# A change to a kernel

A Trainium2 kernel in raw Bass. Each change is traced through the code before it is run; then its result is given, and at the end why.

## The inputs

From the reference program:

~~~python
D_MODEL = 1024
BATCH = 1
SEQ = 512
DEPTH = 1
N_META = 16
POOL_WIDTH = D_MODEL // 2
POOL_WINDOWS = (2, 4, 8, 16)
POOL_GROUP = POOL_WIDTH // len(POOL_WINDOWS)
N_HEADS = 8
HEAD_DIM = 64
ATTN_WIDTH = N_HEADS * HEAD_DIM
Q_BLOCK = 128
RMS_EPS = 1e-6
IN_SIZES = (POOL_WIDTH, POOL_WIDTH, ATTN_WIDTH, ATTN_WIDTH, ATTN_WIDTH, ATTN_WIDTH, N_HEADS, D_MODEL, D_MODEL)
N_IN = 2 * POOL_WIDTH + 4 * ATTN_WIDTH + N_HEADS + 2 * D_MODEL
CHUNK = 64
TOKEN_BLOCK = 128
EPS = 1e-6
SB_HEADS = 8
SB_HEAD_DIM = 64
SB_WIDTH = SB_HEADS * SB_HEAD_DIM
MLA_HEADS = 8
MLA_NOPE_DIM = 64
MLA_ROPE_DIM = 32
MLA_QK_DIM = MLA_NOPE_DIM + MLA_ROPE_DIM
MLA_V_DIM = 64
MLA_Q_RANK = 384
MLA_KV_RANK = 256
MLA_WIDTH = MLA_HEADS * MLA_V_DIM
ROPE_THETA = 10000.0
MIX_WIDTH = SB_WIDTH + MLA_WIDTH
IN_SPLITS = (SB_WIDTH, 2 * SB_WIDTH, 3 * SB_WIDTH,
             3 * SB_WIDTH + MLA_Q_RANK,
             3 * SB_WIDTH + MLA_Q_RANK + MLA_KV_RANK)
PEER_HEADS = 8
PEER_N_KEYS = 128
def setup_inputs(seed=0):
    out = dict(first_inputs(seed))
    for name, value in second_inputs(seed + 1).items():
        if name != "x":
            out[name + "_2"] = value
    return out
def setup_inputs(seed=0):
    import zlib
    import numpy as np
    out = dict(_drawn_inputs(seed))
    spreads = {}
    factors = {'norm_g': 5.179,
     'attn_norm_2': 2.85,
     'cq_norm_2': 5.763,
     'ckv_norm_2': 3.749,
     'q_norm_2': 5.486,
     'k_norm_2': 6.265,
     'sb_out_norm_2': 5.436,
     'mla_out_norm_2': 5.411,
     'ffn_norm_2': 8.0,
     'peer_w_q_2': 5.318,
     'peer_sub_keys_2': 5.292,
     'peer_u_2': 5.856,
     'peer_v_2': 5.298}
    for name, (base, spread) in spreads.items():
        noise = np.random.default_rng([zlib.crc32(name.encode()), seed]).standard_normal(out[name].shape)
        drawn = base * np.exp(spread * noise) if base else spread * noise
        out[name] = __import__('jax').numpy.asarray(drawn.astype(out[name].dtype))
    for name, factor in factors.items():
        out[name] = (out[name] * factor).astype(out[name].dtype)
    return out
~~~

## The kernel

This version passes the check below. Parts that the changes do not touch are left out, as marked.

~~~python
from contextlib import ExitStack
from itertools import chain
import numpy as np
import concourse.bass as bass
from concourse import mybir
ALU = mybir.AluOpType
ACT = mybir.ActivationFunctionType
F32 = mybir.dt.float32
BF16 = mybir.dt.bfloat16
U32 = mybir.dt.uint32
I32 = mybir.dt.int32
AX = mybir.AxisListType.X
P = 128
D = 1024
# ... lines 15 to 19 left out
H = 8
# ... lines 21 to 28 left out
NK = 128
TOPK = 16
# ... lines 31 to 37 left out
TG = NT // G
W = TG * P
LG = META + W
SLOTS = 5
SW = 2048
UNITS = 129
EARLY_BUFS = 6
EARLY_CHUNKS = 16
LAG = 2
HALF = NK // 2
PICK = 8
BUILDS = TG * P // PICK
def build(nc, a, out):
    ctx = ExitStack()
    with ctx:
        def sb(name, shape, dt=F32):
            return ctx.enter_context(nc.sbuf_tensor("sb_" + name, shape, dt))
        def sem(name):
            return ctx.enter_context(nc.semaphore(name))
# ... lines 57 to 75 left out
        iota = sb("iota", [P, NK])
# ... lines 77 to 86 left out
        def cut(at, *shape):
# ... lines 88 to 92 left out
            elif len(shape) == 3:
# ... lines 94 to 166 left out
        dense_w = cut(tb, HALF, TG, P)
        after = tb + HALF * TG * P
        pick_a = cut(after, 2, PICK, HALF)
        rank_t = cut(after + 2 * PICK * HALF, 3 * TG, P)
        pick_j = [cut(skT_at + n * PICK * P, PICK, P) for n in range(2)]
        rank = cut(after, 2, TG * H * TOPK)
        rank_u = cut(after + 2 * TG * H * TOPK, 2, TG * H * TOPK).bitcast(U32)
        x2r = cut(tb, TG, D)
        ostage = cut(tb + TG * D, D)
        last_scores = (UNITS - 5) % SLOTS
        gathered = list(early)
        KEYS = range(len(gathered), len(gathered) + 2 * (first_at - keys_at) // D)
        gathered += [cut(keys_at + n * D, D) for n in range(len(KEYS))]
        RING = range(len(gathered), len(gathered) + (SLOTS - 1) * SW // D)
        for n in range(SLOTS):
            if n != last_scores:
                gathered += [wring[:, n, e * D:(e + 1) * D] for e in range(SW // D)]
        SCORES = range(len(gathered), len(gathered) + SW // D)
        gathered += [wring[:, last_scores, e * D:(e + 1) * D] for e in range(SW // D)]
        OVER = range(len(gathered), len(gathered) + (HALF * TG * P) // D - TG - 1)
        gathered += [cut(tb + (TG + 1 + n) * D, D) for n in range(len(OVER))]
        NB = len(gathered)
        GN, GP, GA2, GC, GKV, GSB, GML = 0, 8, 12, 20, 23, 25, 29
        w_landed = [sem(f"w_landed{i}") for i in range(SLOTS)]
        x_in = sem("x_in"); gain_in = sem("gain_in"); small_in = sem("small_in"); xres_in = sem("xres_in")
        grow_in = sem("grow_in"); consts = sem("consts"); pool_chain = sem("pool_chain")
        dense_done = sem("dense_done"); act_evac = sem("act_evac"); dve_evac = sem("dve_evac")
        act_chain = sem("act_chain"); dve_chain = sem("dve_chain")
        ss_done = sem("ss_done"); norm_rms = sem("norm_rms"); xn_done = sem("xn_done")
        tanh_done = sem("tanh_done"); pooled = sem("pooled"); decay_x = sem("decay_x")
        decay_ln = sem("decay_ln"); decay_done = sem("decay_done")
        s_done = sem("s_done"); max_done = sem("max_done"); exp_done = sem("exp_done")
        norm_done = sem("norm_done"); pT_done = sem("pT_done"); pT_copied = sem("pT_copied")
        pv_done = sem("pv_done"); y_done = sem("y_done"); merged_done = sem("merged_done")
        x1_done = sem("x1_done"); x1_ss = sem("x1_ss"); x1_rms = sem("x1_rms"); xn2_done = sem("xn2_done")
        rope_arg = sem("rope_arg"); trig_done = sem("trig_done")
        lat_ss = sem("lat_ss"); lat_rms = sem("lat_rms"); lat_norm = sem("lat_norm")
        row_sq = sem("row_sq"); rows_squared = sem("rows_squared"); row_rms = sem("row_rms")
        rope_done = sem("rope_done")
        osq_done = sem("osq_done"); og_done = sem("og_done"); oss_done = sem("oss_done")
        oms_done = sem("oms_done"); out_rms = sem("out_rms")
        s2_done = [sem("sb_scores"), sem("ml_scores")]; exp2_done = [sem("sb_exp"), sem("ml_exp")]
        ml_max = sem("ml_max"); ml_norm = sem("ml_norm")
        pT2_done = [sem("sb_pT"), sem("ml_pT")]; pT2_copied = [sem("sb_pT_copied"), sem("ml_pT_copied")]
        pv2_done = sem("pv2_done")
        z_abs = sem("z_abs"); sp_done = sem("sp_done"); zr_done = sem("zr_done")
        wo_done = sem("wo_done"); x2_added = sem("x2_added"); x2_sent = sem("x2_sent"); x2_back = sem("x2_back")
        p_ss = sem("p_ss"); p_rms = sem("p_rms"); p_xn = sem("p_xn"); prep_mm = sem("prep_mm")
        prep_evac = sem("prep_evac"); soft_in = sem("soft_in"); soft_exp = sem("soft_exp")
# ... lines 216 to 227 stand in the diff
            plan.append((bank, by))
        turn = [0]
        def ring(tag, by):
            group(tag, turn[0] % 8, by)
            turn[0] += 1
        evac_sem = {"A": act_evac, "V": dve_evac}
        def evac_count(tag):
            n = index[tag]
            by = plan[n][1]
            return evac_sem[by], sum(b == by for _, b in plan[:n + 1])
        def wait_evac(eng, tag):
            s, n = evac_count(tag)
            eng.wait_ge(s, n)
        def wait_group(eng, tag):
            eng.wait_ge(dense_done, index[tag] + 1)
        def bank(tag):
            return psum[:, plan[index[tag]][0], :]
        def wait_bank(pe, tag):
            n = index[tag]
            before = [m for m in range(n) if plan[m][0] == plan[n][0]]
            if before:
                by = plan[before[-1]][1]
                pe.wait_ge(evac_sem[by], sum(b == by for _, b in plan[:before[-1] + 1]))
        GATES = [(s, c) for s in range(2) for c in range(KC // 2)]
        before_attention, dense_a, dense_v = {}, {}, {}
        for g in range(G):
            for c in range(4):
                ring(f"hT{g}{c}", "AV"[c % 2])
            if g == 0:
                ring("hTm", "V")
            for c in range(2):
                ring(f"zp{g}{c}", "V")
            for c in range(2):
                ring(f"u{g}{c}", "A")
            if g == 0:
                ring("um", "V")
            for c in range(2):
                ring(f"k{g}{c}", "A")
            if g == 0:
                ring("km", "V")
            ring(f"f{g}", "V")
            if g == 0:
                ring("fm", "V")
# ... lines 271 to 314 left out
            dense_a[g] = sum(b == "A" for _, b in plan)
            dense_v[g] = sum(b == "V" for _, b in plan)
# ... lines 317 to 332 left out
        def dense(tag):
            return dense_done, index[tag] + 1
        for g in range(G):
            for name, c0, tag in (("zp", Z, f"zp{g}1"), ("u", U, "um" if g == 0 else f"u{g}1"),
                                  ("k", K, "km" if g == 0 else f"k{g}1"), ("q", Q, f"q{g}1"),
                                  ("v", V, "vm" if g == 0 else f"v{g}1"), ("za", ZA, f"za{g}1")):
                weight(f"{name}{g}", chunks(w_in[:, c0:c0 + 512]), 4, dense(tag))
            for s, g0 in enumerate((G0, G1)):
                for j in range(2):
                    weight(f"g{g}{s}{j}", chunks(w_in[:, g0 + 512 * j:g0 + 512 * j + 512]), 4,
                           dense(f"g{g}{s}{2 * j + 1}"))
            weight(f"wup0{g}", chunks(a["w_up_pool"][0]), 2, dense(f"up1{g}3"))
            weight(f"wup1{g}", chunks(a["w_up_attn"][0]), 2, dense(f"up1{g}3"))
            weight(f"wout{g}", chunks(a["w_out"][0]), 2, dense(f"y{g}11"))
            weight(f"cqkv{g}", chunks(w_in2[:, 1536:2208]), 3, dense(f"ckv{g}1"))
            weight(f"sq{g}", chunks(w_in2[:, 0:512]), 4, dense(f"sq{g}1"))
            weight(f"uq{g}", chunks(a["w_uq_2"][0]), 2, dense(f"uq{g}11"))
            weight(f"ukv{g}", chunks(a["w_ukv_2"][0]), 2, dense(f"ukv{g}11"))
            weight(f"sk{g}", chunks(w_in2[:, 512:1024]), 4, dense(f"sk{g}1"))
            weight(f"sv{g}", chunks(w_in2[:, 1024:1536]), 4, dense(f"sv{g}1"))
            if g == 0:
                weight("subk", a["peer_sub_keys_2"][0].rearrange("c h n d -> n (c h) d"), 16, dense("skT3"))
            for t in range(TG * g, TG * g + TG):
                for kind in range(2):
                    weight(f"wo{kind}{t}", chunks(a["w_o_2"][0][512 * kind:512 * kind + 512]), 2,
                           (wo_done, 4 * t + 3 + kind))
                for j in range(4):
                    weight(f"pq{j}{t}", chunks(a["peer_w_q_2"][0][:, 512 * j:512 * j + 512]), 4,
                           (prep_mm, NP * t + PREP.index(("q", j)) + 1))
        assert len(units) == UNITS
        def slot(n):
            src = units[n][0]
            c, w = src.shape[1], src.shape[2]
            return wring[:, n % SLOTS, 0:c * w].rearrange("p (c w) -> p c w", c=c)
        def wk(name, k):
            n, k0 = [(n, k0) for n, k0, hi in where[name] if k0 <= k < hi][0]
            return slot(n)[:, k - k0, :]
        def wait_weight(pe, name, k):
            for n, k0, _ in where[name]:
                if k == k0:
                    pe.wait_ge(w_landed[n % SLOTS], 16 * (n // SLOTS + 1))
        ATT = [(i, h) for i in range(NT) for h in range(H)]
        NA = TG * H
        def wo_bank(i, n):
            return (7, 4, 5, 6)[n] if i % TG == TG - 1 else 7
        def scores_of(t):
            if t % TG == 0:
                return sc
            if t < TG:
                return x1.rearrange("p a b -> p (a b)").rearrange("p (a b) -> p a b", b=P)
            return wring[:, last_scores, :].rearrange("p (a b) -> p a b", b=P)
        def sums_of(t):
            b = (0, 2, 6, 4)[t]
            return psum[:, b:b + 2, :]
        def prep_ps(t, n):
            return psum[:, (0, 2, 1, 3)[n % 4] if t % TG == TG - 1 else 7, :]
        def meta_ps(n, i):
            if i < NT - 1:
                return psum[0:META, 4 + n % 2, 3 * P:4 * P]
# ... lines 392 to 436 stand in the diff
            had[n] = seen.get(b)
            way = b, order_of_dmas[n][0] == "d"
            uses[way] = uses.get(way, 0) + 1
            count_of[n] = 16 * uses[way]
            seen[b] = n
        def wait_buffer(eng, n):
            b = buf(n)
            if had[n] is not None:
                kind, k, j = order_of_dmas[had[n]]
                if kind == "u":
                    eng.wait_ge(u_used, TOPK * k + j + 1)
                elif kind == "d":
                    eng.wait_ge(d_used, k + 1)
                else:
                    eng.wait_ge(vector_used if on_vector(k, j) else v_used, v_at[k, j] + 1)
            elif b in KEYS:
                eng.wait_ge(s2_done[0], NA * G)
                eng.wait_ge(s2_done[1], NA * G)
                eng.wait_ge(pv2_done, NA * G)
            elif b in RING:
                eng.wait_ge(prep_mm, NP * NT)
            elif b in SCORES:
                eng.wait_ge(prep_mm, NP * NT)
                eng.wait_ge(idx_ready, CHUNKS)
            elif b in OVER:
                eng.wait_ge(d_used, NK)
        block = ctx.enter_context(nc.Block())
        @block.sync
        def _(sp):
            for n, (src, _) in enumerate(units):
                if n >= SLOTS:
                    sp.wait_ge(*units[n - SLOTS][1])
                if n == 2:
# ... lines 470 to 480 stand in the diff
                sp.dma_start(x2r[:, t, :], out[0, t * P:(t + 1) * P, :]).then_inc(x2_back, 16)
            for t in range(NT):
                sp.wait_ge(acc_read, t + 1)
                sp.dma_start(out[0, t * P:(t + 1) * P, :], ostage[:]).then_inc(out_sent, 16)
            sp.wait_ge(out_sent, 16 * NT)
        @block.gpsimd
        def _(gp):
            count = [0]
            def link(ins):
                count[0] += 1
                ins.then_inc(pool_chain, 1)
                gp.wait_ge(pool_chain, count[0])
            nc.gpsimd.memset(ones[:], 1.0)
            nc.gpsimd.memset(eps[:], EPS)
            nc.gpsimd.memset(eye8[:], 0.0)
            nc.gpsimd.memset(masks[:], 0.0)
            for j in range(ROPE // 2):
                nc.gpsimd.memset(freq[:, j:j + 1], float(INV_FREQ[j]))
            nc.gpsimd.memset(identb[:], 0.0)
            link(nc.gpsimd.memset(ident[:], 0.0))
            for m in (ident, identb):
                nc.gpsimd.affine_select(out=m[:], in_=m[:], compare_op=ALU.not_equal, fill=1.0, base=0,
                                        pattern=[[-1, P]], channel_multiplier=1)
            nc.gpsimd.affine_select(out=eye8[:], in_=eye8[:], compare_op=ALU.not_equal, fill=1.0, base=0,
                                    pattern=[[-1, H]], channel_multiplier=1)
            for m in range(2):
                nc.gpsimd.affine_select(out=masks[:, m, :], in_=masks[:, m, :], compare_op=ALU.is_ge, fill=NEG,
                                        base=-m, pattern=[[-1, P]], channel_multiplier=1)
            nc.gpsimd.iota(iota[:], [[1, NK]], base=0, channel_multiplier=0,
                           allow_small_or_imprecise_dtypes=True)
            link(nc.gpsimd.memset(masks[0:64, 2, 64:P], NEG))
            gp.sem_inc(consts, 1)
            def column(at, n, src):
                gp.dma_start(gains[:, at:at + n], src.rearrange("(c p) -> p c", p=P),
                             allow_slow_non_contiguous=True).then_inc(small_in, 16)
            gp.dma_start(f_w[:], chunks(w_in[:, F:F + H]), allow_slow_non_contiguous=True).then_inc(small_in, 16)
            gp.dma_start(gains[0:H, 40:41], a["b_forget"].rearrange("a h -> h a"),
                         allow_slow_non_contiguous=True).then_inc(small_in, 16)
            gp.dma_start(poolw[:], a["pool_w"][0].rearrange("g c d -> c g d")).then_inc(small_in, 16)
            column(GP, 4, a["pool_scale"][0])
            gp.dma_start(gain_row[:], a["final_norm_g"].partition_broadcast(P)).then_inc(small_in, 16)
            column(GA2, 8, a["attn_norm_2"][0])
            column(GC, 3, a["cq_norm_2"][0])
# ... lines 524 to 530 left out
            for n in range(GATHERS):
                kind, k, j = order_of_dmas[n]
# ... lines 533 to 537 left out
                table = a["peer_u_2" if kind == "u" else "peer_v_2"][0]
                t, at_ = k // H, (k % H) * TOPK + j
                nc.gpsimd.indirect_dma_start(gathered[buf(n)], None, table,
                                             bass.IndirectOffsetOnAxis(ap=idx[:, t, at_:at_ + 1], axis=0))\
                    .then_inc(landed[buf(n)], 16)
        SMALL = 16 * 13
        @block.scalar
        def _(act):
# ... lines 546 to 672 left out
            def second_dense(g):
# ... lines 674 to 678 left out
                for t in range(TG):
# ... lines 680 to 686 left out
                    act.sem_inc(act_evac, 1)
# ... lines 688 to 693 left out
                    act.sem_inc(act_evac, 1)
# ... lines 695 to 741 left out
            def evac_prep(t, n):
# ... lines 743 to 745 left out
                if kind == "s":
# ... lines 747 to 749 left out
                    elif t == 2:
                        act.wait_ge(top_done, H)
                    dst = scores_of(t)[:, 4 * j:4 * j + 4, :]
                elif kind == "q":
# ... lines 754 to 863 left out
            def diagonals(k):
                t, c = divmod(k, H)
                act.wait_ge(coef_done, k + 1)
                for j in range(TOPK):
                    if on_vector(k, j):
                        continue
                    n, s = v_at[k, j], c * TOPK + j
                    if n >= 4:
                        act.wait_ge(v_used, n - 3)
                    nc.scalar.activation(diag[:, n % 4, :], ident[:], ACT.Copy, scale=coef[:, t, s:s + 1])\
                        .then_inc(diag_done, 1)
                    yield
            def scaled(b):
                t, at_ = divmod(b % BUILDS * PICK, P)
                act.wait_ge(pick_ones, b + 1)
                for n in range(PICK):
                    last = nc.scalar.activation(pick_a[:, b % 2, n, :], pick_a[:, b % 2, n, :], ACT.Copy,
                                                scale=rank_t[:, 2 * TG + t, at_ + n:at_ + n + 1])
                last.then_inc(pick_scaled, 1)
            def spread(b):
                half, q = divmod(b, BUILDS)
                t, at_ = divmod(q * PICK, P)
                act.wait_ge(pick_used, b + 1)
                if half and q == 0:
                    act.wait_ge(d_used, HALF)
                nc.scalar.copy(dense_w[:, :, t, at_:at_ + PICK],
                               psum[:, 4 + b % 2, :].rearrange("p (s i) -> p i s", s=PICK)).then_inc(spread_done, 1)
            act.wait_ge(rank_mm, 1)
            nc.scalar.copy(rank_t[:, 0:2 * TG, :], psum[:, 4, :].rearrange("p (a b) -> p a b", b=P))\
                .then_inc(rank_copied, 1)
            act.wait_ge(rank_mm, 2)
            nc.scalar.copy(rank_t[:, 2 * TG:3 * TG, :], psum[:, 5, 0:TG * P].rearrange("p (a b) -> p a b", b=P))\
                .then_inc(rank_copied, 1)
            act.wait_ge(rank_copied, 2)
            scaled(0)
            for b in range(BUILDS):
                if b + 1 < BUILDS:
                    scaled(b + 1)
                spread(b)
            k = TG * H
            for kind, m in SEQ:
                if kind == "b":
                    between = [diagonals(m_) for m_ in WITH_BUILD]
                    scaled(BUILDS)
                    for b in range(BUILDS):
                        next(between[0 if b < TOPK else 1])
                        if b + 1 < BUILDS:
                            scaled(BUILDS + b + 1)
                        spread(BUILDS + b)
                elif kind == "v" and m not in WITH_BUILD:
                    if m == CHUNKS - LAG:
                        exp_soft(CHUNKS - 1)
                        gelu(CHUNKS - 1, CHUNKS)
                    for _ in diagonals(m):
                        pass
                elif kind == "u":
                    for _ in range(2):
                        if k < m:
                            exp_soft(k)
                            gelu(k, k + 1)
                            k += 1
        @block.vector
        def _(dve):
            done = [0]
            count = [0]
            def link(ins):
                count[0] += 1
                ins.then_inc(dve_chain, 1)
                dve.wait_ge(dve_chain, count[0])
            def freed(ins, tag):
                done[0] += 1
                assert evac_count(tag) == (dve_evac, done[0]), tag
                ins.then_inc(dve_evac, 1)
            def refine(r, total, n=1):
                rows_, w = r.shape
                t0, t1 = newton[0:rows_, 0, 0:w], newton[0:rows_, 1, 0:w]
                link(nc.vector.scalar_tensor_tensor(t0, total, n * EPS, r, ALU.add, ALU.mult))
                link(nc.vector.scalar_tensor_tensor(t1, t0, -0.5 / n, r, ALU.mult, ALU.mult))
                link(nc.vector.scalar_tensor_tensor(r, t1, 1.5, r, ALU.add, ALU.mult))
            routed = [0] * NT
            dense_over = [False]
            early_over = [False]
            topped = [0]
            def prep_top(k):
                t, h = divmod(k, H)
                dve.wait_ge(prep_evac, NP * t + PREP.index(("s", h // 2)) + 1)
                scores = [scores_of(t)[:, 2 * h + half, :] for half in range(2)]
                for half in range(2):
                    last = nc.vector.max(tops[:, half, 0:8], scores[half])
                link(last)
                for half in range(2):
                    nc.vector.max_index(topi[:, half, 0:8], tops[:, half, 0:8], scores[half])
                yield
                for half in range(2):
                    last = nc.vector.match_replace(spare2[:, half, :], tops[:, half, 0:8], scores[half], BELOW)
                last.then_inc(top_done, 1)
                dve.wait_ge(top_done, k + 1)
                for half in range(2):
# ... lines 962 to 989 left out
                for half in range(2):
                    last = nc.vector.tensor_tensor(onehot[:, half], onehot[:, half], topif[:, half, :].unsqueeze(1)
                                                   .to_broadcast([P, TOPK, TOPK]), ALU.mult)
                link(last)
                yield
                link(nc.vector.tensor_reduce(idxf[:, 0:2, :].rearrange("p a b -> p (a b)"),
                                             onehot.rearrange("p a b c -> p (a b) c"), AX, ALU.add))
                link(nc.vector.scalar_tensor_tensor(idxf[:, 2, :], idxf[:, 0, :], float(NK), idxf[:, 1, :], ALU.mult,
                                                    ALU.add))
                nc.vector.tensor_copy(idx[:, t, cols], idxf[:, 2, :]).then_inc(idx_ready, 1)
                topped[0] += 1
                yield
            def dots(k):
                t, c = divmod(k, H)
                for j in range(TOPK):
                    n = place["u", k] + j
                    s = c * TOPK + j
                    dve.wait_ge(landed[buf(n)], count_of[n])
                    nc.vector.tensor_tensor_reduce(out=gathered[buf(n)], in0=gathered[buf(n)],
                                                   in1=xn[:, t % TG, :], scale=1.0, scalar=0.0, op0=ALU.mult,
                                                   op1=ALU.add, accum_out=coef[:, t, s:s + 1]).then_inc(u_used, 1)
                    yield
            def weigh(k):
                t, c = divmod(k, H)
                cols = slice(c * TOPK, (c + 1) * TOPK)
                dve.wait_ge(soft_exp, k + 1)
                link(nc.vector.reciprocal(pstat[:, 1, k:k + 1], pstat[:, 0, k:k + 1]))
                dve.wait_ge(gelu_done, k + 1)
                nc.vector.scalar_tensor_tensor(coef[:, t, cols], coef[:, t, cols], pstat[:, 1, k:k + 1],
                                               soft[:, t, cols], ALU.mult, ALU.mult).then_inc(coef_done, 1)
            def rows_of_tile(t):
                return x2r[:, t, :] if t < TG else x1[:, t % TG, :]
            def added(k):
                t, c = divmod(k, H)
                for j in range(TOPK):
                    if not on_vector(k, j):
                        continue
                    n = place["v", k] + j
                    s = c * TOPK + j
                    dve.wait_ge(coef_done, k + 1)
                    dve.wait_ge(landed[buf(n)], count_of[n])
                    if v_at[k, j]:
                        dve.wait_ge(vector_used, v_at[k, j])
# ... lines 1033 to 1041 stand in the diff
                if t:
                    dve.wait_ge(out_sent, 16 * t)
                rows_of = rows_of_tile(t)
                nc.vector.tensor_tensor(ostage[:], rows_of, sums_of(t).rearrange("p a b -> p (a b)"),
                                        ALU.add).then_inc(acc_read, 1)
            def experts():
                def tops_of(*ks):
                    for k in ks:
                        while k % H >= routed[k // H]:
                            yield
                        yield from prep_top(k)
                yield from tops_of(*range(H))
                yield from dots(0)
                for k in range(1, 1 + H // 2):
                    yield from tops_of(H + 2 * k - 2, H + 2 * k - 1)
                    yield from dots(k)
                for k in range(1 + H // 2, 2 * H):
                    yield from dots(k)
                split()
                early_over[0] = True
                yield from tops_of(2 * H, 2 * H + 1)
                while not dense_over[0]:
                    yield
                k_top, k_w = 2 * H + 4, 2 * H
                first_rows = dots(16)
                for _ in range(len(KEYS) + 4):
                    next(first_rows)
                yield from tops_of(18)
                third_rows = dots(18)
                between = chain(first_rows, dots(17), tops_of(19), third_rows)
                for b in range(BUILDS):
                    picks(b)
                    next(between)
                for _ in between:
                    pass
                for kind, k in SEQ:
                    if kind == "u":
                        if k not in WITH_FIRST + WITH_SECOND:
                            for _ in range(3):
                                if k_top < CHUNKS and k_top < k + 5:
                                    yield from tops_of(k_top)
                                    k_top += 1
                            yield from dots(k)
                        while k_w <= (CHUNKS - 1 if k == CHUNKS - 1 else k - LAG):
                            weigh(k_w)
                            k_w += 1
                    elif kind == "b":
# ... lines 1089 to 1095 stand in the diff
                            finish(k - 26)
                finish(NT - 1)
            def split():
                dve.wait_ge(u_used, LATE)
                both = idx[:, 0:TG, :].rearrange("p a b -> p (a b)")
                nc.vector.tensor_scalar(rank_u[:, 0, :], both, 7, None, ALU.logical_shift_right)
                link(nc.vector.tensor_scalar(rank_u[:, 1, :], both, NK - 1, None, ALU.bitwise_and))
                nc.vector.tensor_copy(rank[:], rank_u[:]).then_inc(rank_ready, 1)
            def picks(b):
                half, q = divmod(b, BUILDS)
                t, at_ = divmod(q * PICK, P)
                if b < 2:
                    dve.wait_ge(rank_copied, 2)
                else:
                    dve.wait_ge(pick_used, b - 1)
                first_, second_ = [rank_t[:, n * TG + t, at_:at_ + PICK].unsqueeze(2) for n in range(2)]
                nc.vector.tensor_tensor(pick_a[:, b % 2], first_.to_broadcast([P, PICK, HALF]),
                                        iota[:, HALF * half:HALF * (half + 1)].unsqueeze(1)
                                        .to_broadcast([P, PICK, HALF]), ALU.is_equal).then_inc(pick_ones, 1)
                nc.vector.tensor_tensor(pick_j[b % 2], second_.to_broadcast([P, PICK, NK]),
                                        iota[:].unsqueeze(1).to_broadcast([P, PICK, NK]), ALU.is_equal)\
                    .then_inc(pick_done, 1)
            stream = experts()
            def side(n):
                for _ in range(n):
                    next(stream, None)
            def first_norm(g):
                dve.wait_ge(x_in, 16 * (TG + 1) if g == 0 else 16 * (2 * TG + 1))
                dve.wait_ge(norm_rms, 1 if g == 0 else 3)
                refine(stat[:, 8 + TG * g:8 + TG * g + TG], stat[:, TG * g:TG * g + TG])
                for t in range(TG):
                    nc.vector.tensor_scalar(xs[:, t, :], xs[:, t, :], stat[:, 8 + TG * g + t:9 + TG * g + t], None,
                                            ALU.mult).then_inc(xn_done, 1)
                if g == 0:
                    dve.wait_ge(norm_rms, 2)
                    refine(stat[0:META, 12:13], stat[0:META, 4:5])
                    nc.vector.tensor_scalar(xmeta[0:META, :], xmeta[0:META, :], stat[0:META, 12:13], None, ALU.mult)\
                        .then_inc(xn_done, 1)
            def first_dense(g):
                dve.wait_ge(gain_in, 16)
                for c in (1, 3):
                    wait_group(dve, f"hT{g}{c}")
                    freed(nc.vector.tensor_tensor(hT[:, 2 * c:2 * c + 2, META:LG],
# ... lines 1139 to 1171 left out
                dve.sem_inc(decay_x, 1)
                wait_evac(dve, f"u{g}1")
                if g == 0:
                    wait_evac(dve, "um")
                    link(nc.vector.tensor_copy(utail[:], uT[:, :, W:LG]))
                    dve.sem_inc(pooled, 1)
                dve.wait_ge(pooled, (CH + 1) * g + 1)
                for c in range(CH):
# ... lines 1180 to 1189 left out
                    dve.sem_inc(pooled, 1)
# ... lines 1191 to 1250 left out
            def first_output(g):
# ... lines 1252 to 1276 left out
                for t in range(TG):
# ... lines 1278 to 1284 left out
                    dve.sem_inc(x1_done, 1)
# ... lines 1286 to 1300 left out
            def angles():
# ... lines 1302 to 1320 left out
                dve.sem_inc(rope_arg, 1)
            def second_dense(g):
# ... lines 1323 to 1354 left out
                for t in range(TG):
# ... lines 1356 to 1358 left out
                    for j in range(2):
# ... lines 1360 to 1374 left out
                        dve.sem_inc(rope_done, 1)
# ... lines 1376 to 1477 left out
            for _ in stream:
                pass
        @block.tensor
        def _(pe):
# ... lines 1482 to 1568 left out
            def first_attention(g):
                first, end = NA * g, NA * g + NA
                for by in "AV":
                    pe.wait_ge(evac_sem[by], sum(b == by for _, b in plan[:before_attention[g]]))
# ... lines 1573 to 1746 left out
            def second_attention(g):
# ... lines 1748 to 1795 left out
                def project(i, n):
# ... lines 1797 to 1800 left out
                    elif n == 0:
# ... lines 1802 to 1814 left out
                def prepare(t, n):
# ... lines 1816 to 1822 left out
                    elif n >= 4:
# ... lines 1824 to 1833 left out
                    elif kind == "q":
# ... lines 1835 to 1841 left out
                    else:
                        pe.wait_ge(prep_evac, base + PREP.index(("q", j)) + 1)
# ... lines 1844 to 1865 left out
                prepare(i - 1, NP - 1)
                sums(end // 2 - 1)
                for n in range(4):
                    project(i, n)
                for n in range(NP):
                    prepare(i, n)
            for g in range(G):
                first_dense(g)
                first_attention(g)
                first_output(g)
                second_dense(g)
                second_attention(g)
            pe.wait_ge(x2_added, 4 * NT)
            def ranks():
                pe.wait_ge(rank_ready, 1)
                for n in range(2 * TG):
                    last = nc.tensor.transpose(psum[:, 4, n * P:(n + 1) * P],
                                               rank[:, n // TG, (n % TG) * P:(n % TG + 1) * P], ident[:])
                last.then_inc(rank_mm, 1)
                pe.wait_ge(coef_done, TG * H)
                for t in range(TG):
                    last = nc.tensor.transpose(psum[:, 5, t * P:(t + 1) * P], coef[:, t, :], ident[:])
                last.then_inc(rank_mm, 1)
            def build(b):
                pe.wait_ge(pick_done, b + 1)
                pe.wait_ge(pick_scaled, b + 1)
                if b < 2:
                    pe.wait_ge(rank_copied, 2)
                else:
                    pe.wait_ge(spread_done, b - 1)
                for n in range(PICK):
                    last = mm(psum[:, 4 + b % 2, n * HALF:(n + 1) * HALF], pick_j[b % 2][:, n, :],
                              pick_a[:, b % 2, n, :], True, True)
                last.then_inc(pick_used, 1)
            def dense(i):
                if i % HALF == 0:
                    pe.wait_ge(spread_done, BUILDS * (i // HALF + 1))
                if i == 0:
                    pe.wait_ge(prep_evac, NP * NT)
                n = place["d", i]
                pe.wait_ge(tile_landed[buf(n)], count_of[n])
                for t in range(TG):
                    for e in range(2):
# ... lines 1909 to 1917 stand in the diff
                for j in range(TOPK):
                    if on_vector(k, j):
                        continue
                    n = place["v", k] + j
                    row = c * TOPK + j
                    m = v_at[k, j]
                    if row == 0 and t == NT - 1:
                        pe.wait_ge(spread_done, 2 * BUILDS)
                    pe.wait_ge(diag_done, m + 1)
                    pe.wait_ge(landed[buf(n)], count_of[n])
                    for e in range(2):
# ... lines 1929 to 1950 stand in the diff
    import numpy as _np
    import concourse.bacc as _bacc
    from concourse import mybir as _mybir
    from concourse.bass_utils import run_bass_kernel_spmd as _run
    nc = _bacc.Bacc("TRN2", target_bir_lowering=False, num_devices=1)
    arrays, aps = {}, {}
    for name, value in inputs.items():
        v = _np.ascontiguousarray(value)
        arrays[f"in_{name}"] = v
        aps[name] = nc.dram_tensor(f"in_{name}", v.shape, _mybir.dt.from_np(v.dtype), kind="ExternalInput").ap()
    out = nc.dram_tensor("out_0", (1, T, D), F32, kind="ExternalOutput").ap()
    build(nc, aps, out)
    return _run(nc, [arrays], core_ids=[0]).results[0]["out_0"]
~~~

## The check

Each version is built for the chip and then run in the instruction-level simulator with its race detector on. The run must end, and the outputs must be finite and agree with the reference within bounds. A version can fail by a data race, a semaphore race, a deadlock, NaN or inf, wrong values, a read of memory that it has not written, or a refusal by the build. The simulator fills memory that was never written with NaN and refuses most reads of bytes that still belong to an earlier tile. The race detector takes semaphore waits and drains, with what follows from them, as order. Queue order serves between TensorE's matmuls and transposes, except in the row-tile case below; on another engine it does not order a compute instruction's write after an earlier compute instruction's read, whatever the distance. It also counts as data races, when nothing orders them, two engines on one PSUM bank and 32-partition quadrant, reads included; two matmuls from different row tiles of one tiling mode into one bank and quadrant; and two Pool instructions in which different Q7 cores both read or both write the same 16 partitions, the cores being counted from each operand's start partition. A wait on an engine's compute instruction covers its earlier compute instructions. Most reads of SBUF or PSUM bytes last written under another tensor's name are refused, padding included.

## Change 1, to the kernel above

~~~diff
--- before.py
+++ after.py
@@ -216,12 +216,12 @@
         idx_ready = sem("idx_ready"); top_done = sem("top_done")
         landed = [sem(f"gathered{i}") for i in range(NB)]
         u_used = sem("u_used"); v_used = sem("v_used"); vector_used = sem("vector_used"); gelu_done = sem("gelu_done")
-        coef_done = sem("coef_done"); diag_done = sem("diag_done"); acc_done = sem("acc_done")
+        coef_done = sem("coef_done"); diag_done = sem("diag_done");
         acc_read = sem("acc_read"); out_sent = sem("out_sent")
         rank_ready = sem("rank_ready"); rank_mm = sem("rank_mm"); rank_copied = sem("rank_copied")
         pick_ones = sem("pick_ones"); pick_done = sem("pick_done"); pick_scaled = sem("pick_scaled"); pick_used = sem("pick_used"); spread_done = sem("spread_done")
         d_used = sem("d_used")
-        tile_landed = {b: sem(f"tile{b}") for b in list(KEYS) + list(RING)}
+        tile_landed = {b: sem(f"tile{b}") for b in RING}
         plan, index = [], {}
         def group(tag, bank, by):
             index[tag] = len(plan)
@@ -392,45 +392,47 @@
             return psum[0:META, 2 * (n % 2) + 1, P:2 * P]
         CHUNKS = NT * H
         EARLY = [("u", k) for k in range(EARLY_CHUNKS)]
-        SEQ = [("u", 16), ("u", 17), ("u", 18)]
-        tiles = iter(range(NK))
-        def stream(n):
-            return [("d", next(tiles)) for _ in range(n)]
-        for m in range(19, 24):
-            SEQ += stream(12) + [("u", m)]
-        SEQ += stream(4) + [("b", 0), ("u", 24), ("v", 16), ("u", 25), ("v", 17)]
-        for m in range(26, 31):
-            SEQ += [("u", m)] + stream(12) + [("v", m - 8)]
-        SEQ += [("v", 23)] + stream(4) + [("v", k) for k in range(24, 29)] + [("u", 31)]
-        SEQ += [("v", k) for k in range(29, CHUNKS)]
-        WITH_FIRST, WITH_SECOND = (16, 17, 18), (24, 25)
+        FIRST_TILES = [("d", i) for i in range(HALF)]
+        LAST_TILES = [("d", i) for i in range(HALF, NK)]
+        BEFORE = [("u", k) for k in range(16, 24)]
+        BESIDE = [("b", 0), ("u", 24), ("v", 16), ("v", 17)]
+        LATER = [item for k in range(25, 31) for item in (("u", k), ("v", k - 7))]
+        LAST = [("v", 24), ("v", 25), ("v", 26), ("u", 31)] + [("v", k) for k in range(27, CHUNKS)]
+        SEQ = BEFORE + BESIDE + LATER + LAST
+        WITH_FIRST, WITH_SECOND = (16, 17, 18), (24,)
         WITH_BUILD = (16, 17)
         order_of_dmas, place = [], {}
-        for kind, k in EARLY + SEQ:
+        for kind, k in EARLY + FIRST_TILES + LAST_TILES + SEQ:
             place[kind, k] = len(order_of_dmas)
             order_of_dmas += [(kind, k, j) for j in range({"u": TOPK, "v": TOPK, "d": 1, "b": 0}[kind])]
         GATHERS = len(order_of_dmas)
         assert GATHERS == CHUNKS * TOPK + (CHUNKS - EARLY_CHUNKS) * TOPK + NK
         LATE = EARLY_CHUNKS * TOPK
-        OPEN = place["d", NK - 1] + 1
+        ROWS = LATE + NK
+        OPEN = place["v", 24]
         def on_vector(k, j):
-            return k not in WITH_BUILD and j % 2 == 1
+            return k not in WITH_BUILD and (n_of(k) < OPEN or j % 2 == 1)
+        def n_of(k):
+            return place["v", k]
         v_at, taken = {}, {False: 0, True: 0}
         for k in range(EARLY_CHUNKS, CHUNKS):
             for j in range(TOPK):
                 v_at[k, j] = taken[on_vector(k, j)]
                 taken[on_vector(k, j)] += 1
-        opening = list(KEYS) + list(range(4)) + list(RING)
-        first_ring = list(KEYS) + list(RING)
-        second_ring = list(OVER) + list(SCORES) + first_ring
+        tile_ring = list(RING)[:-2]
+        row_ring = list(KEYS) + list(RING)[-2:]
+        opening = list(KEYS) + list(range(4)) + list(RING)[-2:]
+        last_ring = list(OVER) + list(SCORES) + tile_ring + row_ring
         def buf(n):
             if n < LATE:
                 return n % EARLY_BUFS
-            if n < LATE + len(opening):
-                return opening[n - LATE]
+            if n < ROWS:
+                return tile_ring[(n - LATE) % len(tile_ring)]
+            if n < ROWS + len(opening):
+                return opening[n - ROWS]
             if n < OPEN:
-                return first_ring[(n - LATE - len(opening)) % len(first_ring)]
-            return second_ring[(n - OPEN) % len(second_ring)]
+                return row_ring[(n - ROWS - len(opening)) % len(row_ring)]
+            return last_ring[(n - OPEN) % len(last_ring)]
         uses, count_of, had, seen = {}, {}, {}, {}
         for n in range(GATHERS):
             b = buf(n)
@@ -470,11 +472,10 @@
                     sp.wait_ge(x_in, 16 * (TG + 1))
                 sp.dma_start(slot(n), src).then_inc(w_landed[n % SLOTS], 16)
             table = a["peer_v_2"][0]
-            for n in range(LATE, GATHERS):
-                kind, i, _ = order_of_dmas[n]
-                if kind == "d":
-                    wait_buffer(sp, n)
-                    sp.dma_start(gathered[buf(n)], table[i * P:(i + 1) * P, :]).then_inc(tile_landed[buf(n)], 16)
+            for n in range(LATE, ROWS):
+                i = n - LATE
+                wait_buffer(sp, n)
+                sp.dma_start(gathered[buf(n)], table[i * P:(i + 1) * P, :]).then_inc(tile_landed[buf(n)], 16)
             sp.wait_ge(x2_sent, 16 * TG)
             sp.wait_ge(d_used, NK)
             for t in range(TG):
@@ -1033,9 +1034,12 @@
                     nc.vector.scalar_tensor_tensor(rows_of_tile(t), gathered[buf(n)], coef[:, t, s:s + 1],
                                                    rows_of_tile(t), ALU.mult, ALU.add).then_inc(vector_used, 1)
             def finish(t):
-                dve.wait_ge(acc_done, t + 1)
                 if t < TG:
+                    dve.wait_ge(d_used, NK)
                     dve.wait_ge(x2_back, 16 * TG)
+                else:
+                    dve.wait_ge(v_used, sum(not on_vector(k, j) for k in range(EARLY_CHUNKS, H * t + H)
+                                            for j in range(TOPK)))
                 mine = sum(on_vector(k, j) for k in range(EARLY_CHUNKS, H * t + H) for j in range(TOPK))
                 if t >= TG:
                     dve.wait_ge(vector_used, mine)
@@ -1089,7 +1093,8 @@
                         between = chain(*[dots(k_) for k_ in WITH_SECOND])
                         for b in range(BUILDS):
                             picks(BUILDS + b)
-                            next(between)
+                            for _ in range(2):
+                                next(between, None)
                     elif kind == "v" and k not in WITH_BUILD:
                         added(k)
                         if k in (26, 27, 28):
@@ -1909,9 +1914,6 @@
                         last = mm(sums_of(t)[:, e, :], dense_w[:, i % HALF, t, :],
                                   gathered[buf(n)][:, 512 * e:512 * e + 512], i == 0, i == NK - 1)
                 last.then_inc(d_used, 1)
-                if i == NK - 1:
-                    pe.wait_ge(d_used, NK)
-                    pe.sem_inc(acc_done, TG)
             def weighted(k):
                 t, c = divmod(k, H)
                 last_row = max(r for r in range(H * TOPK) if not on_vector(H * t + r // TOPK, r % TOPK))
@@ -1929,22 +1931,20 @@
                         last = mm(sums_of(t)[:, e, :], diag[:, m % 4, :],
                                   gathered[buf(n)][:, 512 * e:512 * e + 512], row == 0, row == last_row)
                     last.then_inc(v_used, 1)
-                    if row == last_row:
-                        pe.wait_ge(v_used, m + 1)
-                        pe.sem_inc(acc_done, 1)
                     yield
             ranks()
             for b in range(BUILDS):
                 build(b)
-            for kind, k in SEQ:
-                if kind == "d":
-                    dense(k)
-                elif kind == "b":
-                    between = [weighted(k_) for k_ in WITH_BUILD]
-                    for b in range(BUILDS):
-                        build(BUILDS + b)
-                        next(between[0 if b < TOPK else 1])
-                elif kind == "v" and k not in WITH_BUILD:
+            for i in range(HALF):
+                dense(i)
+            between = [weighted(k_) for k_ in WITH_BUILD]
+            for b in range(BUILDS):
+                build(BUILDS + b)
+                next(between[0 if b < TOPK else 1])
+            for i in range(HALF, NK):
+                dense(i)
+            for kind, k in LAST:
+                if kind == "v":
                     for _ in weighted(k):
                         pass
 def kernel(**inputs):
~~~

### Trace

1. The hunks, in order.
 - Semaphores: `acc_done` goes, and `tile_landed` now covers RING only.
 - Schedule: all 128 table tiles now come ahead of the late rows. `SEQ` becomes BEFORE, BESIDE, LATER, LAST. `on_vector` takes every row of v18 to v23. `tile_ring`, `row_ring` and `last_ring` replace the old rings.
 - SP: one loop over `range(LATE, ROWS)`.
 - DVE `finish`: waits on `d_used` and `v_used`.
 - DVE builds: two `next(between, None)` per pick, with only dots(24) in `between`.
 - PE: the `sem_inc` blocks go. Order is now 32 builds, 64 tiles, 32 builds with v16/v17, 64 tiles, then LAST.

2. Sizes. SEQ of 512 gives NT=4. WITH_BUILD supplies 32 rows, one per build, so BUILDS=32 and TG=2. HALF=64. RING has 4*2=8 buffers, SCORES 2, and OVER 64*256/1024-2-1=13. Call len(KEYS) K; its size lines are left out. `for _ in range(len(KEYS) + 4): next(first_rows)` has no default and dots(16) yields 16 times, so the passing code needs K+4<=16, hence K<=12. `tile_ring` is 6, `row_ring` K+2, and `last_ring` 13+2+6+K+2 = 23+K, at most 35.

3. Are tiles safe in `tile_ring`? Tile 0 waits `prep_mm` for all weight reads. Tile 6 reuses tile 0's buffer and waits `d_used` 1; tile 127 waits for tile 121. Counts are per (buffer, is-d), and each tile uses `tile_landed` of a RING buffer, so no key is missing. Rows of v24 onward that reuse these buffers wait on the last tile's `d_used`. This closes.

4. Does `finish` still cover the sums? t=0 and t=1 wait `d_used` 128, incremented by the last matmul of dense(127). For t=2 the PE rows are v16 and v17: 32. For t=3 there are 32+8*8=96. Both are increments on the final matmuls themselves, and a wait on one covers earlier ones. For t=2, `last_row` is 31, as v18 to v23 go to the vector side, so row 0 starts and row 31 ends the group in banks 6 and 7. `vector_used` must reach 96 for t=2. No fault here.

5. Does OVER overwrite live weights? OVER lies in `dense_w`, and wait_buffer demands `d_used` NK. `x2r` reload waits the same, and `ostage` is first written after finish(0)'s wait. Closed.

6. Second build loop: can v16's gathers starve? v16 row 0 reuses the buffer of u24 row 16-(K+2)=14-K. DVE reaches picks(35) having taken u24 rows 0 to 5. picks(35) waits `pick_used` 34, meaning build(33), which PE issues only after weighted row 0. So row 0 must be gatherable with rows 0 to 5 consumed: 14-K<=5, or K>=9. With K=8 this would hang. K's defining lines are left out, so this place stays open.

7. The tail: who supplies `gelu_done` for chunk 31? DVE at u31 runs `while k_w <= (CHUNKS - 1 if k == CHUNKS - 1 else k - LAG)`. After u30 the last weighed chunk is 28, so u31 runs weigh(29), weigh(30), weigh(31). weigh(31) waits `soft_exp` 32 and `gelu_done` 32. On ACT the u31 item makes gelu calls only for `k < m`, so up to 30. Chunk 31 comes only from `if m == CHUNKS - LAG`, the v item 30. In ACT's queue that follows `diagonals` of 27, 28 and 29.

8. Can ACT get through diagonals(29) while DVE sits in weigh(31)? Each diagonal with n>=4 waits `v_used` n-3. v29 has 8 PE rows, n0 to n0+7. The diagonal n0+7 needs `v_used` n0+4, so PE must finish n0 to n0+3, which are rows j=0,2,4,6 of v29. Each waits `landed[buf(n)]`.

9. Gather positions from OPEN: v24 0-15, v25 16-31, v26 32-47, u31 48-63, v27 64-79, v28 80-95, v29 96-111. A position reuses the buffer of the position 23+K lower. v27 row 1 is position 65, an odd row, so `on_vector` is true and only DVE `added(27)` frees it. Its buffer is wanted next by position 65+23+K = 88+K. At K=12 that is 100, v29 row 4; at K=8 it is 96, v29 row 0; smaller K blocks sooner. The Pool queue stops there in `eng.wait_ge(vector_used ...)`.

10. Could DVE have run added(27) already? Its loop takes v24, v25, v26, then u31 with weigh(31), and only then v27. No. u31's own rows at 48-63 reuse positions at or below 40 for K>=0, so dots(31) can complete and DVE does arrive at weigh(31).

11. Follow the best case, K=12. v29 rows 0 to 3 land. PE finishes n0 and n0+1, so `v_used` is n0+2. Row 4 never lands. ACT makes diagonals to n0+5, and n0+6 needs `v_used` n0+3. ACT stops before item v30, so gelu for chunk 31 is never issued. DVE waits for ACT, ACT for PE, PE for a gather, Pool for DVE. The cycle is closed for every K allowed by step 2.

12. Was the old order different? It had v24 to v28 ahead of u31, so only v29 stood between u31 and v30 on ACT, with earlier odd rows already freed by DVE. The placement in LAST creates the cycle.

13. Weighing. No race or wrong sum appeared in steps 3 to 5. Step 6 may hang earlier, depending on K. Step 9 hangs for any K up to 12, on every schedule, because each queue is in program order. Forecast: the run stops in a deadlock around weigh(31), or in the second builds if K is below 9.

Verdict before the run: it deadlocks (chance of passing: 5 in 100).

### Result

The version deadlocked.

~~~text
DeadlockException: Deadlock detected!
simulate(): machine quiescent with 22 timeline(s) still parked — deadlock:
  core 0 I-10895: parked on SemWait { wait: SyncWait { sync_type: semaphore, id: 176, ant_name: Some("soft_exp"), wait_mode: sem_ge_imm, wait_value: Some(32), wait_reg: None }, receive_overhead_ns: 7 }
  core 0 I-16615: parked on SemWait { wait: SyncWait { sync_type: semaphore, id: 202, ant_name: Some("gathered23"), wait_mode: sem_ge_imm, wait_value: Some(528), wait_reg: None }, receive_overhead_ns: 29 }
  core 0 I-3570: parked on SemWait { wait: SyncWait { sync_type: semaphore, id: 220, ant_name: Some("vector_used"), wait_mode: sem_ge_imm, wait_value: Some(121), wait_reg: None }, receive_overhead_ns: 8 }
  core 0 I-569: parked on SemWait { wait: SyncWait { sync_type: semaphore, id: 224, ant_name: Some("acc_read"), wait_mode: sem_ge_imm, wait_value: Some(2), wait_reg: None }, receive_overhead_ns: 0 }
  core 0 I-6094: parked on SemWait { wait: SyncWait { sync_type: semaphore, id: 219, ant_name: Some("v_used"), wait_mode: sem_ge_imm, wait_value: Some(74), wait_reg: None }, receive_overhead_ns: 8 }
[cut]
~~~

## Trying a fix

Steps 7 to 11 found this fault: DVE awaits soft_exp 32, ACT v_used 74, PE gathered23 at 528, likely v29 row 2, and Pool vector_used 121, row 1 of v27. Putting v27 and v28 before u31 in LAST frees those rows before weigh(31).

~~~diff
--- before.py
+++ after.py
@@ -398,5 +398,5 @@
         BESIDE = [("b", 0), ("u", 24), ("v", 16), ("v", 17)]
         LATER = [item for k in range(25, 31) for item in (("u", k), ("v", k - 7))]
-        LAST = [("v", 24), ("v", 25), ("v", 26), ("u", 31)] + [("v", k) for k in range(27, CHUNKS)]
+        LAST = [("v", k) for k in range(24, 29)] + [("u", 31)] + [("v", k) for k in range(29, CHUNKS)]
         SEQ = BEFORE + BESIDE + LATER + LAST
         WITH_FIRST, WITH_SECOND = (16, 17, 18), (24,)
~~~

Every v29 gather now reuses a v27 or v28 row, released before DVE enters weigh(31). ACT can finish v29 and issue chunk 31's activations. OPEN and the ring sizes stay, and buffer counts follow the new order. finish(2) now precedes u31 but needs only completed v16 to v23 work. The parked counts show the second builds were passed. A race hidden behind the deadlock is the remaining risk. Chance of passing: 88 in 100.

The patched version passed the check.

The run confirms the order; the patched version was not run on a chip. The patch cures the cycle but gives up the placement of u31 ahead of v27 and v28. "released before DVE enters `weigh(31)`" holds for odd rows; PE frees the even ones, for which it needs nothing that DVE does from `weigh(31)` on. `finish(2)` also waits `out_sent` 32. The fixed test `m == CHUNKS - LAG` is the other place to mend.

## Why change 1 failed

The deciding rule comes from the code's waits: a queue stops at its first unmet wait, so work that another queue waits for must not lie behind a buffer that the other frees only after that wait. Before the change, DVE ran `added(27)` and `added(28)` ahead of u31, which protected v29's gathers. A chip would hang too: the Trainium skill's page on debugging hangs names unsatisfiable semaphore waits as a cause.

The trace in hindsight. Steps 7 to 11 decide it, and they hold. Step 2 bounded K without the left-out size lines. The message fixes it: the blocked row and the vector row it waits for are positions 98 and 65 from `OPEN`, so 23 + K = 33 and K = 10. Step 11 worked K = 12, with row 4 blocked; with 10 the blocked row is j = 2. The doubt of step 6 is settled: it needed K of at least 9, and the run went past the second builds. Step 12 names the protection of the older order, which the patched version restores in `LAST`.

To carry over. When a schedule list read by several engine queues is reordered, check every hard-coded position, such as `m == CHUNKS - LAG`, at which one queue issues work that another waits for. Count whether the buffers between those two points suffice if the waiting engine frees none after its wait begins.
